# A change to a kernel

A Trainium2 kernel in raw Bass. Each change is traced through the code before it is run; then its result is given, and at the end why.

## The inputs

From the reference program:

~~~python
D_MODEL = 1024
BATCH = 1
SEQ = 512
DEPTH = 1
D_MIX = D_MODEL
D_ATT = D_MIX // 2
D_HYENA = D_MIX - D_ATT
DIFF_HEAD_DIM = 64
V_HEAD_DIM = 2 * DIFF_HEAD_DIM
N_DIFF_HEADS = D_ATT // V_HEAD_DIM
N_HYENA_GROUPS = 8
HYENA_GROUP_DIM = D_HYENA // N_HYENA_GROUPS
D_IN = 3 * D_ATT + 3 * D_HYENA
HYENA_SHORT_CONV = 3
HYENA_EMB_DIM = 33
HYENA_FILTER_ORDER = 64
HYENA_DECAY_TARGET = 1e-2
HYENA_FAST_DECAY = 0.3
HYENA_SLOW_DECAY = 1.5
D_FF = 2816
REL_BUCKETS = 32
REL_MAX_DIST = 128
Q_BLOCK = 128
RMS_EPS = 1e-6
kernel_name = "hymba_diffattn_hyena_macaron_encoder"
F32 = jnp.float32
_drawn_inputs = setup_inputs
def setup_inputs(seed: int = 0) -> dict:
    key = jax.random.key(seed)
    ks = iter(jax.random.split(key, 48))
    def nrm(shape, scale):
        return jax.random.normal(next(ks), shape, F32) * scale
    def gain(shape):
        return 1.0 + nrm(shape, 0.02)
    D, L, FO, E = D_MODEL, DEPTH, HYENA_FILTER_ORDER, HYENA_EMB_DIM
    return {
        "x": nrm((BATCH, SEQ, D), 1.0),
        "rel_bias": nrm((REL_BUCKETS, N_DIFF_HEADS), 0.2),
        "ffn1_norm": gain((L, D)),
        "ffn1_w_gate": nrm((L, D, D_FF), D ** -0.5),
        "ffn1_w_up": nrm((L, D, D_FF), D ** -0.5),
        "ffn1_w_down": nrm((L, D_FF, D), D_FF ** -0.5),
        "mix_norm": gain((L, D)),
        "w_in": nrm((L, D, D_IN), D ** -0.5),
        "lambda_q1": nrm((L, DIFF_HEAD_DIM), 0.1),
        "lambda_k1": nrm((L, DIFF_HEAD_DIM), 0.1),
        "lambda_q2": nrm((L, DIFF_HEAD_DIM), 0.1),
        "lambda_k2": nrm((L, DIFF_HEAD_DIM), 0.1),
        "diff_subln": gain((L, V_HEAD_DIM)),
        "hy_conv_w": nrm((L, HYENA_SHORT_CONV, 3 * D_HYENA), HYENA_SHORT_CONV ** -0.5),
        "hy_conv_b": nrm((L, 3 * D_HYENA), 0.02),
        "hy_f_w1": nrm((L, E, FO), E ** -0.5),
        "hy_f_b1": nrm((L, FO), 0.02),
        "hy_f_w2": nrm((L, FO, FO), FO ** -0.5),
        "hy_f_b2": nrm((L, FO), 0.02),
        "hy_f_w3": nrm((L, FO, FO), FO ** -0.5),
        "hy_f_b3": nrm((L, FO), 0.02),
        "hy_f_w4": nrm((L, FO, 2 * D_HYENA), FO ** -0.5),
        "hy_f_freq": gain((L, FO)),
        "hy_bias": nrm((L, D_HYENA), 1.0),
        "hy_out_norm": gain((L, D_HYENA)),
        "w_out": nrm((L, D_MIX, D), D_MIX ** -0.5),
        "ffn2_norm": gain((L, D)),
        "ffn2_w_gate": nrm((L, D, D_FF), D ** -0.5),
        "ffn2_w_up": nrm((L, D, D_FF), D ** -0.5),
        "ffn2_w_down": nrm((L, D_FF, D), D_FF ** -0.5),
        "final_norm": gain((D,)),
    }
def setup_inputs(seed=0):
    import zlib
    import numpy as np
    out = dict(_drawn_inputs(seed))
    spreads = {}
    factors = {'ffn1_norm': 4.617,
     'lambda_k1': 8.0,
     'lambda_q2': 8.0,
     'diff_subln': 7.276,
     'hy_conv_b': 2.856,
     'hy_f_b1': 3.487,
     'hy_f_b2': 3.319,
     'hy_f_b3': 2.706,
     'hy_f_freq': 5.004,
     'hy_out_norm': 5.692,
     'ffn2_norm': 8.0,
     'final_norm': 2.777}
    for name, (base, spread) in spreads.items():
        noise = np.random.default_rng([zlib.crc32(name.encode()), seed]).standard_normal(out[name].shape)
        drawn = base * np.exp(spread * noise) if base else spread * noise
        out[name] = __import__('jax').numpy.asarray(drawn.astype(out[name].dtype))
    for name, factor in factors.items():
        out[name] = (out[name] * factor).astype(out[name].dtype)
    return out
~~~

## The kernel

This version passes the check below. Parts that the changes do not touch are left out, as marked.

~~~python
from contextlib import ExitStack
import math
import numpy as np
import concourse.bass as bass
from concourse import mybir
F32 = mybir.dt.float32
F32R = mybir.dt.float32r
ALU = mybir.AluOpType
ACT = mybir.ActivationFunctionType
AX = mybir.AxisListType
P = 128
D = 1024
S = 512
FF = 2816
KD = D // P
NF = FF // P
NT = S // P
HEADS = 4
DK = 64
NG = 4
# ... lines 21 to 33 left out
N_MIX = N_DOWN1 + 3 * KD
N_OUT = N_MIX + 6 * HEADS
N_FF2 = N_OUT + KD
# ... lines 37 to 47 stand in the diff
COLS = {}
_at = 0
for _name, _n in (("ffn1_norm", KD), ("mix_norm", KD), ("ffn2_norm", KD), ("final_norm", KD),
# ... lines 51 to 58 left out
def build(nc, a, out):
    ctx = ExitStack()
    with ctx:
        def sem(name):
            return ctx.enter_context(nc.semaphore(name))
# ... lines 64 to 66 left out
        def place(name, shape, dt=F32, at=None):
            size = 4 * int(np.prod(shape[1:]))
            if at is None:
                at = top[0]
                top[0] += (size + 31) // 32 * 32
            t = nc.alloc_sbuf_tensor_at(name, shape, dt, offset=at)
            return t, at
        resid, _ = place("resid", [P, KD, S])
        x_hi, x_hi_at = place("x_hi", [P, KD, S], F32R)
        x_lo, x_lo_at = place("x_lo", [P, KD, S], F32R)
        raw, _ = place("raw", [P, RAW, 8, P])
        w_hi, _ = place("w_hi", [P, SPLIT, 8, P], F32R)
        w_lo, _ = place("w_lo", [P, SPLIT, 8, P], F32R)
        ident, _ = place("ident", [P, P])
        ones, _ = place("ones", [P, P])
        halves, _ = place("halves", [P, P])
        cols, _ = place("cols", [P, NCOLS])
        eps, _ = place("eps", [P, 1])
        rinv, _ = place("rinv", [P, S])
        ssq, _ = place("ssq", [P, S])
        lam_in, _ = place("lam_in", [P, 4, DK])
        lam, _ = place("lam", [P, 8])
        mix_r, _ = place("mix_r", [P, 48])
        soft, _ = place("soft", [P, 8])
        mlp_c, _ = place("mlp_c", [FO, 4])
        cos_t, _ = place("cos_t", [P, NT, FQ])
        sin_t, _ = place("sin_t", [P, NT, FQ])
        cos_i, _ = place("cos_i", [P, 2, S])
        sin_i, _ = place("sin_i", [P, 2, S])
        act3, _ = place("act3", [FO, S])
        silu, silu_at = place("silu", [P, 2, S])
        mlp_u, tmp2_at = place("mlp_u", [FO, S])
        mlp_k, _ = place("mlp_k", [FO, S])
        _, vec_at = place("vec_room", [P, 2, S])
        hid_at = top[0]
        h_hi, _ = place("h_hi", [P, NF, S], F32R)
        h_lo, _ = place("h_lo", [P, NF, S], F32R)
# ... lines 104 to 107 left out
        hdiff, _ = place("hdiff", [P, NT, S])
# ... lines 109 to 111 left out
        k_t, _ = place("k_t", [P, S])
        v_t, _ = place("v_t", [P, S])
        v_nat, _ = place("v_nat", [P, NT, P])
        attn, attn_at = place("attn", [P, NT, S])
        attn_t, attn_t_at = place("attn_t", [P, NT, S])
        att_o, att_o_at = place("att_o", [P, HEADS, S])
        zpad, _ = place("zpad", [P, 3, 520])
        x0c, _ = place("x0c", [P, NG, S])
        vx, _ = place("vx", [P, NG, S])
        vx_nat, vx_nat_at = place("vx_nat", [P, NT, S])
        assert top[0] <= end
        sq, _ = place("sq", [P, 2, S], at=silu_at)
        logit, _ = place("logit", [P, 2, S], at=silu_at)
        prob, _ = place("prob", [P, 2, S], at=tmp2_at)
        conv, _ = place("conv", [P, 2, S], at=vec_at)
        vec, _ = place("vec", [HEADS, 2 * S], at=vec_at)
        decay, _ = place("decay", [P, NT, S], at=attn_at)
        decay_b, _ = place("decay_b", [P, S], at=attn_t_at)
        w4, _ = place("w4", [FO, 2 * D_HY], at=att_o_at)
        spec_p, _ = place("spec_p", [P, NT, S], at=attn_at)
        spec_q, _ = place("spec_q", [P, NT, S], at=attn_t_at)
# ... lines 133 to 139 stand in the diff
        x_nat, _ = place("x_nat", [P, NT, D], at=hid_at)
        late_at = hid_at + 4 * (2 * NF - 7) * S
        z_t, _ = place("z_t", [EMB, S], at=late_at)
        w1, _ = place("w1", [EMB, FO], at=late_at + 4 * S)
        w2, _ = place("w2", [FO, FO], at=late_at + 4 * (S + FO))
        act_a, _ = place("act_a", [FO, 2, S], at=late_at + 4 * 2 * S)
        w3, _ = place("w3", [FO, FO], at=late_at + 4 * 4 * S)
        rel, _ = place("rel", [BUCKETS, HEADS], at=late_at + 4 * (4 * S + FO))
        onehot, _ = place("onehot", [BUCKETS, 2 * S], at=late_at + 4 * 5 * S)
        ma_hi, _ = place("ma_hi", [P, HEADS, S], F32R, at=q_t_at)
        ma_lo, _ = place("ma_lo", [P, HEADS, S], F32R, at=tmp2_at)
        mh_hi, _ = place("mh_hi", [P, NG, S], F32R, at=attn_at)
        mh_lo, _ = place("mh_lo", [P, NG, S], F32R, at=attn_t_at)
        squares, _ = place("squares", [P, HEADS, S], at=x_hi_at)
        squares_h, _ = place("squares_h", [P, NG, S], at=x_lo_at)
        x_fin, _ = place("x_fin", [P, KD, S], at=x_lo_at)
        o_nat, _ = place("o_nat", [P, NT, D], at=x_hi_at)
        rcol, _ = place("rcol", [P, 8], at=silu_at)
        bank = [ctx.enter_context(nc.psum_tensor(f"bank{i}", [P, S], F32)) for i in range(8)]
        vec_dram = nc.dram_tensor("vec_dram", [HEADS, 2 * S], F32, kind="Internal").ap()
        raw_landed = [sem(f"raw_landed{i}") for i in range(RAW)]
        w_hi_made, w_split, w_used = sem("w_hi_made"), sem("w_split"), sem("w_used")
        x_landed = [sem(f"x_landed{k}") for k in range(4)]
        gain_landed = sem("gain_landed")
        ident_landed, cols_landed, mlp_landed, lam_landed, dft_landed, late_landed, filt_landed = (
            sem(n) for n in ("ident_landed", "cols_landed", "mlp_landed", "lam_landed",
                             "dft_landed", "late_landed", "filt_landed"))
        vec_stored, stored = sem("vec_stored"), sem("stored")
        bias_landed = [sem(f"bias_landed{i}") for i in range(2)]
        consts_set, halves_zero, pads_set = sem("consts_set"), sem("halves_zero"), sem("pads_set")
        x_turned, resid_set, resid_sq, ssq_added, x_hi_made, x_split = (
            sem(n) for n in ("x_turned", "resid_set", "resid_sq", "ssq_added", "x_hi_made", "x_split"))
        ssq_summed, root_made, rinv_made = sem("ssq_summed"), sem("root_made"), sem("rinv_made")
        gate_scaled, gate_act, up_scaled, h_made, h_hi_made, h_split = (
            sem(n) for n in ("gate_scaled", "gate_act", "up_scaled", "h_made", "h_hi_made", "h_split"))
        mlp_sum, mlp_arg, mlp_act, vec_sum, vec_set = (
            sem(n) for n in ("mlp_sum", "mlp_arg", "mlp_act", "vec_sum", "vec_set"))
        lam_dot, lam_exp = sem("lam_dot"), sem("lam_exp")
        filt_sum, filt_read, filt_set = sem("filt_sum"), sem("filt_read"), sem("filt_set")
        proj_read, score_sum, logit_set, max_set, prob_set, attn_set = (
            sem(n) for n in ("proj_read", "score_sum", "logit_set", "max_set", "prob_set", "attn_set"))
        v_turned, v_set, attn_turned, attn_t_set, pv_sum, att_o_set = (
# ... lines 182 to 187 stand in the diff
        mix_wide = sem("mix_wide")
        mix_sq, mix_col_sum, mix_root, mix_inv, mix_spread, mix_scaled, mix_hi_made, mix_split = (
            sem(n) for n in ("mix_sq", "mix_col_sum", "mix_root", "mix_inv", "mix_spread", "mix_scaled",
                             "mix_hi_made", "mix_split"))
        fin_set, fin_turned, fin_nat_even, col_sum, col_root, out_scaled = (
            sem(n) for n in ("fin_set", "fin_turned", "fin_nat_even", "col_sum", "col_root", "out_scaled"))
        fin_nat_odd = sem("fin_nat_odd")
        dve_chain = sem("dve_chain")
        def wait(eng, s, count):
            if not (isinstance(count, int) and count <= 0):
                eng.wait_ge(s, count)
# ... lines 199 to 205 left out
        N_STAGE = [0, N_DOWN1, N_OUT, N_DOWN2]
# ... lines 207 to 209 left out
        def _(sp):
            def load(src, kb, n0, stride=0, i=0):
                slot = n0 % RAW
                wait(sp, w_split, number(n0 - RAW + 1, stride, i))
# ... lines 214 to 216 left out
                sp.dma_start(dst, src).then_inc(raw_landed[slot], 16)
            def others():
                sp.dma_start(z_t[:], a["c_z"]).then_inc(mlp_landed, 16)
                sp.dma_start(w1[:], a["hy_f_w1"][0]).then_inc(mlp_landed, 16)
                with nc.allow_non_contiguous_dma(reason="columns of constants"):
# ... lines 222 to 225 left out
                    for name, key in (("mix_norm", "mix_norm"), ("ffn2_norm", "ffn2_norm"),
                                      ("conv_b", "hy_conv_b"), ("hy_bias", "hy_bias"), ("hy_out_norm", "hy_out_norm"),
                                      ("subln", "diff_subln")):
                        src = a[key].rearrange("o (k p) -> p (o k)", p=P)
                        sp.dma_start(cols[:, COLS[name]:COLS[name] + src.shape[1]], src).then_inc(cols_landed, 16)
# ... lines 231 to 276 left out
            for t in range(NT):
                wait(sp, out_scaled, t + 1)
# ... lines 279 to 281 left out
        def _(pool):
# ... lines 283 to 289 left out
            def squares(s):
                wait(pool, ssq_summed, s)
                nc.gpsimd.memset(ssq[:], 0.0).then_inc(ssq_added, 1)
                with pool.Fori(0, KD // 2) as i:
                    for b in range(2):
                        pool.wait_ge(resid_sq, number(KD * s + b + 1, 2, i))
                        pool.wait_ge(ssq_added, number((KD + 1) * s + b + 1, 2, i))
                        nc.gpsimd.tensor_tensor(ssq[:], ssq[:], sq[:, b, :], ALU.add).then_inc(ssq_added, 1)
# ... lines 298 to 303 left out
            nc.gpsimd.memset(zpad[:], 0.0).then_inc(pads_set, 1)
            for h in range(HEADS):
# ... lines 306 to 311 stand in the diff
        def _(act):
            act.dma_start(ident[:], a["c_ident"]).then_inc(ident_landed, 16)
# ... lines 314 to 316 left out
            def split(kb, n0, stride=0, i=0):
                slot, half = n0 % RAW, n0 % SPLIT
                act.wait_ge(raw_landed[slot], number(16 * (n0 // RAW + 1), 16 * stride // RAW, i))
                wait(act, w_used, number(n0 - SPLIT + 1, stride, i))
                nc.scalar.copy(w_hi[:, half, 0:kb, :], raw[:, slot, 0:kb, :]).then_inc(w_hi_made, 1)
            def resid_block(s, j, stride=0, i=0):
                at = number(j, stride, i)
                act.wait_ge(resid_set, number(KD * s + j + 1, stride, i))
                wait(act, ssq_added, number((KD + 1) * s + j, stride, i))
# ... lines 326 to 335 left out
            def gate_up(ffn, n_first, i, first=False):
                for b in range(2):
# ... lines 338 to 346 left out
                    wait(act, h_made, number(f0 - 1, 2, i))
# ... lines 348 to 375 left out
            def exps(h, qb):
                for c in range(2):
                    n = 2 * (NT * h + qb) + c
                    act.wait_ge(max_set, n + 1)
                    wait(act, attn_set, NT * h + qb)
                    nc.scalar.activation(prob[:, c, :], logit[:, c, :], ACT.Exp, bias=soft[:, c:c + 1],
                                         scale=-1.0, accum_out=soft[:, 2 + c:3 + c]).then_inc(prob_set, 1)
            def tap(h, m):
                act.wait_ge(proj_read, 6 * h + 3 + m + 1)
                if m:
                    wait(act, vx_set, h)
# ... lines 387 to 393 left out
            def attended(h):
                for kt in range(NT):
                    act.wait_ge(attn_turned, NT * h + kt + 1)
                    nc.scalar.copy(attn_t[:, kt, :], bank[4 + kt % 2][:]).then_inc(attn_t_set, 1)
                act.wait_ge(pv_sum, h + 1)
                nc.scalar.copy(att_o[:, h, :].rearrange("p (t q) -> p t q", t=NT), back_to_front(bank[6][:])).then_inc(att_o_set, 1)
            for h in range(HEADS):
# ... lines 401 to 409 left out
                split(8, n + 2)
                if h:
                    turned_values(h - 1)
                    attended(h - 1)
                split(8, n + 3)
                act.wait_ge(v_turned, h + 1)
                nc.scalar.copy(v_nat[:], bank[7][:].rearrange("p (t c) -> p t c", t=NT)).then_inc(v_set, 1)
                split(8, n + 4)
                exps(h, 0)
                split(8, n + 5)
                exps(h, 1)
                tap(h, 0)
                split(8, n + 6)
                exps(h, 2)
                tap(h, 1)
            def mix_square(k):
                act.wait_ge(att_o_set if k < 4 else hy_o_set, k % 4 + 1)
                src, dst = (att_o, squares) if k < 4 else (hy_o, squares_h)
                nc.scalar.activation(dst[:, k % 4, :], src[:, k % 4, :], ACT.Square).then_inc(mix_sq, 1)
# ... lines 429 to 435 stand in the diff
                act.wait_ge(mix_inv, 3)
                few = mix_r[:, 16 + 8 * g:24 + 8 * g]
                nc.scalar.copy(squares_h[:, g, :].rearrange("p (c w) -> p c w", w=64),
                               bass.AP(few.tensor, few.offset, [few.ap[0], [1, 8], [0, 64]])).then_inc(mix_wide, 1)
            def mix_hi(k):
                act.wait_ge(mix_scaled, k + 1)
                dst, gain = (ma_hi[:, k, :], col("subln")) if k < 4 else (mh_hi[:, k - 4, :], col("hy_out_norm", k - 4))
                src = att_o[:, k, :] if k < 4 else hy_o[:, k - 4, :]
                nc.scalar.activation(dst, src, ACT.Copy, scale=gain).then_inc(mix_hi_made, 1)
            exps(3, 3)
            tap(3, 2)
            def kernel_even(k):
                act.wait_ge(kern_sum, k + 1)
                nc.scalar.copy(sig[:, k, :], bank[2 * (k % 2)][:]).then_inc(kern_even, 1)
            def forward_even(f):
                for k in range(2):
                    act.wait_ge(dft_sum, 4 * f + 2 * k + 1)
                    nc.scalar.copy(even[:, 2 * f + k, :], bank[FORWARD_BANKS[f][2 * k]][:]).then_inc(spec_even, 1)
            split(8, N_OUT + 1)
            kernel_even(0)
            for k in range(3):
                mix_square(k)
# ... lines 458 to 484 stand in the diff
                        resid_block(2, 2 * pair)
                        resid_block(2, 2 * pair + 1)
# ... lines 487 to 498 left out
        def _(dve):
            links = [0]
            def link(ins):
                links[0] += 1
                ins.then_inc(dve_chain, 1)
                dve.wait_ge(dve_chain, links[0])
            def split(kb, n0, stride=0, i=0):
                slot, half = n0 % RAW, n0 % SPLIT
                dve.wait_ge(w_hi_made, number(n0 + 1, stride, i))
                nc.vector.tensor_tensor(w_lo[:, half, 0:kb, :], raw[:, slot, 0:kb, :],
                                        w_hi[:, half, 0:kb, :].bitcast(F32), ALU.subtract).then_inc(w_split, 1)
            def resid_add(s, j, stride=0, i=0):
                at = number(j, stride, i)
                per = PER_BLOCK[s]
                if s == 2:
                    dve.wait_ge(w_used, N_OUT + OUT_DONE[j // 2] + 1)
# ... lines 515 to 518 left out
                if s == 2:
                    ins = nc.vector.tensor_tensor(resid[:, at, :], resid[:, at, :], acc, ALU.add)
                else:
                    ins = nc.vector.scalar_tensor_tensor(resid[:, at, :], acc, 0.5, resid[:, at, :], ALU.mult, ALU.add)
                ins.then_inc(resid_set, 1)
            def resid_split(s, j, stride=0, i=0):
                at = number(j, stride, i)
                dve.wait_ge(x_hi_made, number(KD * s + j + 1, stride, i))
                nc.vector.scalar_tensor_tensor(x_lo[:, at, :], resid[:, at, :], cols[:, bass.ds(at + COLS[GAIN[s]], 1)],
                                               x_hi[:, at, :].bitcast(F32), ALU.mult, ALU.subtract).then_inc(x_split, 1)
# ... lines 529 to 619 left out
            def project(h, m, dst):
                n = 6 * h + m
                dve.wait_ge(w_used, N_MIX + n + 1)
                src, r = bank[n % 2][:], rinv[:]
                if m == 0:
                    src, r = (x.rearrange("p (t q) -> p t q", t=NT) for x in (src, r))
                    dst = back_to_front(dst)
                nc.vector.tensor_tensor(dst, src, r, ALU.mult).then_inc(proj_read, 1)
            def filters(t):
# ... lines 629 to 633 left out
                nc.vector.tensor_tensor(back, b, decay_b[:] if t == 0 else decay[:, t, :], ALU.mult).then_inc(filt_read, 1)
                dve.wait_ge(filt_read, 2 * t + 2)
                nc.vector.tensor_tensor(hsum[:, t, :], hdiff[:, t, :], back, ALU.add).then_inc(filt_set, 1)
                nc.vector.tensor_tensor(hdiff[:, t, :], hdiff[:, t, :], back, ALU.subtract).then_inc(filt_set, 1)
            def logits(h, qb):
                if qb == 0:
                    dve.wait_ge(bias_landed[h % 2], 16 * (h // 2 + 1))
                for c in range(2):
                    n = 2 * (NT * h + qb) + c
                    dve.wait_ge(score_sum, n + 1)
                    wait(dve, prob_set, n - 1)
                    near = bias[:, h % 2, (NT - 1 - qb) * P:(NT - 1 - qb) * P + S]
                    nc.vector.scalar_tensor_tensor(logit[:, c, :], bank[2 + c][:], -(DK ** -0.5), near,
                                                   ALU.mult, ALU.subtract).then_inc(logit_set, 1)
# ... lines 648 to 651 left out
            def combine(h, qb):
# ... lines 653 to 658 left out
                nc.vector.scalar_tensor_tensor(attn[:, qb, :], prob[:, 0, :], soft[:, 4:5], prob[:, 1, :],
                                               ALU.mult, ALU.add).then_inc(attn_set, 1)
# ... lines 661 to 665 left out
            def values(h):
                taps(h, 2)
                nc.vector.tensor_tensor(vx[:, h, :], conv[:, 0, :], conv[:, 1, :], ALU.mult).then_inc(vx_set, 1)
            dve.wait_ge(pads_set, 1)
            for h in range(HEADS):
# ... lines 671 to 681 left out
                split(8, n + 2)
                project(h, 0, q_t[:])
                split(8, n + 3)
# ... lines 685 to 688 left out
                project(h, 1, k_t[:])
                project(h, 2, v_t[:])
                logits(h, 0)
                split(8, n + 4)
                combine(h, 0)
                logits(h, 1)
                split(8, n + 5)
                project(h, 3, zpad[:, 0, 1:S + 1])
                combine(h, 1)
                taps(h, 0)
                logits(h, 2)
                split(8, n + 6)
# ... lines 701 to 708 stand in the diff
                at, n = ((0, 12), (12, 4), (16, 32))[part]
                dve.wait_ge(mix_root, part + 1)
                nc.vector.reciprocal(mix_r[:, at:at + n], mix_r[:, at:at + n]).then_inc(mix_inv, 1)
            def mix_scale(k):
                dve.wait_ge(mix_spread, k + 1)
                dst = att_o[:, k, :] if k < 4 else hy_o[:, k - 4, :]
                nc.vector.scalar_tensor_tensor(dst, dst, (1.0 - LAMBDA_INIT) if k < 4 else 1.0, bank[MIX_BANK[k]][:],
                                               ALU.mult, ALU.mult).then_inc(mix_scaled, 1)
            def mix_lo(k):
                dve.wait_ge(mix_hi_made, k + 1)
                src, hi, lo, gain = ((att_o[:, k, :], ma_hi[:, k, :], ma_lo[:, k, :], col("subln")) if k < 4 else
                                     (hy_o[:, k - 4, :], mh_hi[:, k - 4, :], mh_lo[:, k - 4, :], col("hy_out_norm", k - 4)))
# ... lines 721 to 726 stand in the diff
                                                    bank[LONG_BANKS[g]][:].rearrange("p (r m) -> p m r", r=2),
                                                    ALU.mult, ALU.add))
                nc.vector.tensor_tensor(hy_o[:, g, :], hy_o[:, g, :], x0c[:, g, :], ALU.mult).then_inc(hy_o_set, 1)
            def kernel_spectrum(k):
                dve.wait_ge(kern_even, k + 1)
                f = k % 2
                evens, odd = sig[:, k, :], bank[2 * f + 1]
                dst = kern_p if k < 2 else kern_q
                nc.vector.tensor_tensor(dst[:, f, :], evens, odd[:], ALU.add)
                x, y = (evens, odd[:]) if k < 2 else (odd[:], evens)
                ins = nc.vector.tensor_tensor(dst[:, 2 + f, :], x, y, ALU.subtract)
                if k == 2:
                    link(ins)
                    ins = nc.vector.tensor_copy(kern_q[0:1, 2, :], odd[0:1, :])
                ins.then_inc(kern_set, 1)
            kernel_spectrum(0)
            split(8, N_OUT + 1)
# ... lines 744 to 753 stand in the diff
            mix_invert(1)
            mix_scale(3)
            mix_lo(3)
            dve.wait_ge(kern_set, 5)
            def mult(dst, x, y):
                return nc.vector.tensor_tensor(dst, x, y, ALU.mult)
            for f in range(2):
                cos_even, sin_even = even[:, 2 * f, :], even[:, 2 * f + 1, :]
                cos_odd, sin_odd = (bank[FORWARD_BANKS[f][k]] for k in (1, 3))
                near_a, far_a, near_b, far_b = (sig[:, i, :] for i in range(4))
                near_p, far_p, near_q, far_q = kern_p[:, f, :], kern_p[:, 2 + f, :], kern_q[:, f, :], kern_q[:, 2 + f, :]
                dve.wait_ge(spec_even, 2 * f + 1)
                dve.wait_ge(dft_sum, 4 * f + 2)
                nc.vector.tensor_tensor(near_a, cos_even, cos_odd[:], ALU.add)
# ... lines 768 to 773 stand in the diff
                    link(ins)
                    nc.vector.tensor_copy(sig[0:1, 2, :], even[0:1, 1, :])
# ... lines 776 to 793 stand in the diff
                    link(ins)
                    nc.vector.tensor_copy(sig[0:1, 0, :], prod[0:1, 0, :])
                    ins = nc.vector.tensor_copy(sig[0:1, 1, :], prod[0:1, 2, :])
# ... lines 797 to 826 stand in the diff
                        for j in (2 * pair, 2 * pair + 1):
                            resid_add(2, j)
# ... lines 829 to 836 left out
            link(nc.vector.reciprocal(rcol[:, 4:8], rcol[:, 0:4]))
# ... lines 838 to 843 left out
            for t in range(NT):
                nc.vector.tensor_scalar(o_nat[:, t, :], o_nat[:, t, :], rcol[:, 4 + t:5 + t], None, ALU.mult).then_inc(out_scaled, 1)
        @block.tensor
        def _(pe):
            def tile(dst, operand, n0, stride=0, i=0, first=True, last=True, ready=None):
                half = n0 % SPLIT
                pe.wait_ge(w_split, number(n0 + 1, stride, i))
# ... lines 851 to 863 left out
            def gate_up(ffn, n_first, i, first=False, other=None):
                for b in range(2):
                    f0 = NF * ffn + b
                    n = n_first + 2 * b
                    wait(pe, h_split, number(f0 - 1, 2, i))
# ... lines 869 to 874 left out
            def down(s, i, first=False):
                for j in range(4):
                    pe.wait_ge(resid_set, number(KD * s + j - 1, 4, i))
# ... lines 878 to 881 left out
            def mlp(k):
                src = (z_t[:], act_a[:, 0, :], act_a[:, 1, :])[k]
                if k == 0:
                    pe.wait_ge(mlp_landed, 16 * 8)
                wait(pe, mlp_act, k)
                nc.tensor.matmul(bank[6][0:FO, :], (w1, w2, w3)[k][:], src, start=True, stop=True).then_inc(mlp_sum, 1)
            pe.wait_ge(ident_landed, 16)
            for j in range(KD):
                if j % 2 == 0:
                    pe.wait_ge(x_landed[j // 2], 16)
                wait(pe, resid_set, j - 3)
# ... lines 893 to 907 left out
            def project(h, m):
                n = 6 * h + m
                wait(pe, proj_read, n - 1)
                tile(bank[n % 2][:], x_ops, N_MIX + n, ready=(x_split, KD) if n == 0 else None)
            def scores(h, qb):
                for c in range(2):
                    wait(pe, logit_set, 2 * (NT * h + qb) + c - 1)
# ... lines 915 to 919 left out
            def turn_values(h):
                pe.wait_ge(vx_set, h + 1)
                pe.wait_ge(v_set, min(h + 1, HEADS))
# ... lines 923 to 925 left out
            def attend(h):
                pe.wait_ge(attn_set, NT * (h + 1))
                def turn(kt):
                    wait(pe, attn_t_set, NT * h + kt - 1)
# ... lines 930 to 935 left out
                wait(pe, att_o_set, h)
                for kt in range(NT):
                    pe.wait_ge(attn_t_set, NT * h + kt + 1)
# ... lines 939 to 942 left out
            for h in range(HEADS):
# ... lines 944 to 947 left out
                if h == 0:
                    pe.wait_ge(filt_landed, 16 * 3)
                    pe.wait_ge(root_made, 2)
                    for t in range(NT):
                        wait(pe, filt_read, 2 * (t - 1))
# ... lines 953 to 959 left out
                pe.wait_ge(proj_read, 6 * h + 2)
                scores(h, 0)
                pe.wait_ge(proj_read, 6 * h + 3)
                wait(pe, vx_nat_set, h)
                wait(pe, filt_read, 2 * NT)
# ... lines 965 to 967 left out
                project(h, 3)
                scores(h, 1)
                project(h, 4)
                scores(h, 2)
                project(h, 5)
                scores(h, 3)
            def col_sums(k):
                pe.wait_ge(mix_sq, k + 1)
                for t in range(NT):
                    if k < 4:
                        ins = nc.tensor.matmul(bank[7][:, 4 * k + t:4 * k + t + 1], squares[:, k, t * P:(t + 1) * P], ones[:, 0:1],
# ... lines 979 to 985 stand in the diff
                if k < 4:
# ... lines 987 to 999 stand in the diff
                        cs = mix_r[:, 4 * k + t:4 * k + t + 1].to_broadcast([P, P])
                    else:
                        cs = squares_h[:, k - 4, t * P:(t + 1) * P]
                    ins = nc.tensor.matmul(dst[:, t * P:(t + 1) * P], cs, ident[:], start=True, stop=True)
                ins.then_inc(mix_spread, 1)
            pe.wait_ge(dft_landed, 16 * 4)
            pe.wait_ge(filt_set, 2 * NT)
            def kernel_sums(k):
# ... lines 1008 to 1017 stand in the diff
            for h in range(3):
# ... lines 1019 to 1032 stand in the diff
            ins.then_inc(kern_sum, 1)
            pe.wait_ge(vx_nat_set, NG)
            col_sums(3)
# ... lines 1036 to 1041 stand in the diff
                                               start=t == 0, stop=t == 1)
                    ins.then_inc(dft_sum, 1)
                    if between and k == 2:
# ... lines 1045 to 1051 stand in the diff
                                                   spec[:, 2 * f + parity, g * P:(g + 1) * P],
                                                   table[:, f, parity * FQ:(parity + 1) * FQ],
                                                   start=(f, k, parity) == (0, 0, 0), stop=(f, k, parity) == (1, 1, 1))
                        if f == 1 and k == 1:
                            ins.then_inc(long_sum, 1)
            forward(0, between=lambda: spread(3))
            pe.wait_ge(mix_scaled, HEADS)
# ... lines 1059 to 1074 stand in the diff
                    ins = nc.tensor.matmul(dst, w_lo[:, half, 2 * k + jj, :], hi[:, k, :], start=False,
# ... lines 1076 to 1095 stand in the diff
            down(3, 0, first=True)
            down(3, 1)
            pe.wait_ge(resid_set, 4 * KD)
# ... lines 1099 to 1160 left out
~~~

## The check

Each version is built for the chip and then run in the instruction-level simulator with its race detector on. The run must end, and the outputs must be finite and agree with the reference within bounds. A version can fail by a data race, a semaphore race, a deadlock, NaN or inf, wrong values, a read of memory that it has not written, or a refusal by the build. The simulator fills memory that was never written with NaN and refuses most reads of bytes that still belong to an earlier tile.

## Change 1, to the kernel above

~~~diff
--- before.py
+++ after.py
@@ -37,11 +37,11 @@
 N_DOWN2 = N_FF2 + 2 * NF
 N_END = N_DOWN2 + 3 * KD
 assert all(n % RAW == 0 for n in (N_DOWN1, N_MIX, N_OUT, N_FF2, N_DOWN2, N_END))
-MIX_BANK = (4, 5, 4, 3, 1, 4, 5, 1)
+MIX_BANK = (4, 5, 4, 3, 5, 4, 5, 4)
 X_BANKS = (3, 4, 5, 6)
-OUT_TILES = [(0, 0), (0, 1), (1, 0), (1, 1), (0, 2), (1, 2), (0, 3), (1, 3)]
+OUT_TILES = [(0, 0), (0, 1), (0, 2), (1, 0), (1, 1), (1, 2), (0, 3), (1, 3)]
 OUT_DONE = [OUT_TILES.index((1, pair)) for pair in range(4)]
-OUT_BANKS = [(2, 3), (6, 7), (4, 5), (2, 3)]
+OUT_BANKS = [(3, 6), (2, 7), (0, 1), (4, 5)]
 FQ = S // 2
 FORWARD_BANKS = [(0, 1, 4, 5), (6, 7, 3, 2)]
 LONG_BANKS = (0, 1, 4, 5)
@@ -133,7 +133,7 @@
         prod, _ = place("prod", [P, 8, S], at=hsum_at)
         sig, _ = place("sig", [P, 4, S], at=x_lo_at)
         even, _ = place("even", [P, 4, S], at=x_hi_at)
-        row0, _ = place("row0", [1, 2, S], at=silu_at)
+        row0, _ = place("row0", [1, 3, S], at=silu_at)
         hy_o, _ = place("hy_o", [P, NG, S], at=hsum_at + 4 * NT * S)
         kern_p, _ = place("kern_p", [P, NT, S], at=x_hi_at + 4 * 4 * S)
         kern_q, _ = place("kern_q", [P, NT, S], at=x_lo_at + 4 * 4 * S)
@@ -182,6 +182,8 @@
             sem(n) for n in ("v_turned", "v_set", "attn_turned", "attn_t_set", "pv_sum", "att_o_set"))
         tap_set, conv_set, vx_set, vx_turned, vx_nat_set = (
             sem(n) for n in ("tap_set", "conv_set", "vx_set", "vx_turned", "vx_nat_set"))
+        prod_set, prod_read, spec_q_set, pool_chain = (
+            sem(n) for n in ("prod_set", "prod_read", "spec_q_set", "pool_chain"))
         kern_even, spec_even = sem("kern_even"), sem("spec_even")
         kern_sum, kern_set, dft_sum, spec_read, spec_set, long_sum, hy_o_set = (
             sem(n) for n in ("kern_sum", "kern_set", "dft_sum", "spec_read", "spec_set", "long_sum", "hy_o_set"))
@@ -306,6 +308,34 @@
                 wait(pool, logit_set, 2 * NT * (h - 1))
                 toeplitz = bass.AP(vec_dram.tensor, vec_dram.offset + h * 2 * S, [[1, P], [1, bias_w]])
                 pool.dma_start(bias[:, h % 2, :], toeplitz).then_inc(bias_landed[h % 2], 16)
+            def own(ins):
+                chain[0] += 1
+                ins.then_inc(pool_chain, 1)
+                pool.wait_ge(pool_chain, chain[0])
+            chain = [0]
+            add_or_mult = nc.gpsimd.tensor_tensor
+            for f in range(2):
+                pool.wait_ge(prod_set, 2 * f + 1)
+                if f == 0:
+                    add_or_mult(row0[:, 0, :], sig[0:1, 2, :], kern_q[0:1, 2, :], ALU.mult)
+                    own(add_or_mult(row0[:, 1, :], sig[0:1, 3, :], kern_q[0:1, 0, :], ALU.mult))
+                    own(add_or_mult(row0[:, 0, :], row0[:, 0, :], row0[:, 1, :], ALU.add))
+                near, far = even[:, 2 * f, :], even[:, 2 * f + 1, :]
+                add_or_mult(near, prod[:, 4, :], prod[:, 5, :], ALU.add)
+                ins = add_or_mult(far, prod[:, 6, :], prod[:, 7, :], ALU.add)
+                ins.then_inc(prod_read, 1)
+                pool.wait_ge(prod_read, 2 * f + 1)
+                if f == 0:
+                    pool.wait_ge(prod_set, 2)
+                    add_or_mult(row0[:, 2, :], prod[0:1, 1, :], prod[0:1, 3, :], ALU.subtract).then_inc(prod_read, 1)
+                add_or_mult(spec_q[:, 2 * f, :], near, far, ALU.subtract)
+                ins = add_or_mult(spec_q[:, 2 * f + 1, :], near, far, ALU.add)
+                if f == 0:
+                    own(ins)
+                    pool.wait_ge(prod_read, 2)
+                    nc.gpsimd.tensor_copy(spec_q[0:1, 0, :], row0[:, 2, :])
+                    ins = nc.gpsimd.tensor_copy(spec_q[0:1, 1, :], row0[:, 0, :])
+                ins.then_inc(spec_q_set, 1)
             squares(2)
             squares(3)
         @block.scalar
@@ -429,7 +459,7 @@
             def mix_rms(part):
                 act.wait_ge(mix_col_sum, (3, 4, 8)[part])
                 at, n = ((0, 12), (12, 4), (16, 32))[part]
-                src = bank[0][:, 0:n] if part == 2 else bank[7][:, at:at + n]
+                src = bank[4][:, 0:n] if part == 2 else bank[7][:, at:at + n]
                 nc.scalar.activation(mix_r[:, at:at + n], src, ACT.Sqrt, bias=eps[:],
                                      scale=1.0 / (64 if part == 2 else P)).then_inc(mix_root, 1)
             def mix_widen(g):
@@ -458,27 +488,28 @@
             kernel_even(1)
             mix_rms(0)
             kernel_even(2)
+            attended(3)
+            mix_square(3)
             mix_hi(0)
             mix_hi(1)
-            attended(3)
-            mix_hi(2)
-            mix_square(3)
             turned_values(3)
             kernel_even(3)
+            mix_hi(2)
             mix_rms(1)
             forward_even(0)
             mix_hi(3)
             forward_even(1)
+            split(8, N_OUT + 2)
+            split(8, N_OUT + 3)
             for k in range(4, 8):
                 mix_square(k)
             mix_rms(2)
             for g in range(NG):
                 mix_widen(g)
-            split(8, N_OUT + 2)
+            split(8, N_OUT + 4)
             for k in range(4, 8):
                 mix_hi(k)
-            split(8, N_OUT + 3)
-            for n in range(3, KD):
+            for n in range(4, KD):
                 split(8, N_OUT + n + 1)
                 for pair in range(4):
                     if n == (OUT_DONE[pair] + 1 if pair < 3 else KD - 1):
@@ -701,8 +732,8 @@
                 project(h, 4, zpad[:, 1, 1:S + 1])
                 combine(h, 2)
                 taps(h, 1)
+            project(3, 5, zpad[:, 2, 1:S + 1])
             logits(3, 3)
-            project(3, 5, zpad[:, 2, 1:S + 1])
             combine(3, 3)
             values(3)
             def mix_invert(part):
@@ -721,6 +752,8 @@
                 nc.vector.scalar_tensor_tensor(lo, src, gain, hi.bitcast(F32), ALU.mult, ALU.subtract).then_inc(mix_split, 1)
             def long_out(g):
                 dve.wait_ge(long_sum, g + 1)
+                if g == 0:
+                    dve.wait_ge(prod_read, 3)
                 by_parity = "p (m r) -> p m r"
                 link(nc.vector.scalar_tensor_tensor(hy_o[:, g, :].rearrange(by_parity, r=2), vx[:, g, :].rearrange(by_parity, r=2),
                                                     col("hy_bias", g),
@@ -744,10 +777,12 @@
             kernel_spectrum(1)
             mix_invert(0)
             kernel_spectrum(2)
-            for k in range(3):
+            for k in range(2):
                 mix_scale(k)
                 mix_lo(k)
             kernel_spectrum(3)
+            mix_scale(2)
+            mix_lo(2)
             dve.wait_ge(kern_sum, 5)
             dve.wait_ge(kern_set, 4)
             nc.vector.tensor_copy(kern_q[0:1, 0, :], bank[6][0:1, :]).then_inc(kern_set, 1)
@@ -768,6 +803,8 @@
                 nc.vector.tensor_tensor(far_a, cos_even, cos_odd[:], ALU.subtract)
                 dve.wait_ge(spec_even, 2 * f + 2)
                 dve.wait_ge(dft_sum, 4 * f + 4)
+                if f:
+                    dve.wait_ge(prod_read, 2)
                 nc.vector.tensor_tensor(near_b, sin_even, sin_odd[:], ALU.add)
                 ins = nc.vector.tensor_tensor(far_b, sin_odd[:], sin_even, ALU.subtract)
                 if f == 0:
@@ -776,18 +813,15 @@
                     ins = nc.vector.tensor_copy(sig[0:1, 3, :], sin_odd[0:1, :])
                 ins.then_inc(spec_read, 1)
                 dve.wait_ge(spec_read, f + 1)
+                mult(prod[:, 4, :], near_a, near_q)
+                mult(prod[:, 5, :], near_b, near_p)
+                mult(prod[:, 6, :], far_a, far_q)
+                mult(prod[:, 7, :], far_b, far_p).then_inc(prod_set, 1)
                 mult(prod[:, 0, :], near_a, near_p)
                 mult(prod[:, 1, :], near_b, near_q)
                 mult(prod[:, 2, :], far_a, far_p)
-                ins = mult(prod[:, 3, :], far_b, far_q)
-                if f == 0:
-                    mult(row0[:, 0, :], sig[0:1, 2, :], kern_q[0:1, 2, :])
-                    ins = mult(row0[:, 1, :], sig[0:1, 3, :], kern_q[0:1, 0, :])
-                link(ins)
-                mult(prod[:, 4, :], near_a, near_q)
-                mult(prod[:, 5, :], near_b, near_p)
-                mult(prod[:, 6, :], far_a, far_q)
-                link(mult(prod[:, 7, :], far_b, far_p))
+                mult(prod[:, 3, :], far_b, far_q).then_inc(prod_set, 1)
+                dve.wait_ge(prod_set, 2 * f + 2)
                 nc.vector.tensor_tensor(near_a, prod[:, 0, :], prod[:, 1, :], ALU.subtract)
                 ins = nc.vector.tensor_tensor(far_a, prod[:, 2, :], prod[:, 3, :], ALU.subtract)
                 if f == 0:
@@ -797,30 +831,22 @@
                 link(ins)
                 nc.vector.tensor_tensor(spec_p[:, 2 * f, :], near_a, far_a, ALU.add)
                 nc.vector.tensor_tensor(spec_p[:, 2 * f + 1, :], near_a, far_a, ALU.subtract).then_inc(spec_set, 1)
-                nc.vector.tensor_tensor(near_b, prod[:, 4, :], prod[:, 5, :], ALU.add)
-                link(nc.vector.tensor_tensor(far_b, prod[:, 6, :], prod[:, 7, :], ALU.add))
-                nc.vector.tensor_tensor(spec_q[:, 2 * f, :], near_b, far_b, ALU.subtract)
-                ins = nc.vector.tensor_tensor(spec_q[:, 2 * f + 1, :], near_b, far_b, ALU.add)
-                if f == 0:
-                    link(ins)
-                    nc.vector.tensor_tensor(spec_q[0:1, 0, :], prod[0:1, 1, :], prod[0:1, 3, :], ALU.subtract)
-                    ins = nc.vector.tensor_tensor(spec_q[0:1, 1, :], row0[:, 0, :], row0[:, 1, :], ALU.add)
-                ins.then_inc(spec_set, 1)
-                dve.wait_ge(spec_set, 2 * f + 2)
+                dve.wait_ge(spec_set, f + 1)
+            split(8, N_OUT + 2)
             for g in range(NG):
                 long_out(g)
+            split(8, N_OUT + 3)
             mix_invert(2)
             mix_scale(4)
             mix_scale(5)
-            split(8, N_OUT + 2)
             mix_lo(4)
             mix_scale(6)
             mix_lo(5)
             mix_scale(7)
             mix_lo(6)
             mix_lo(7)
-            split(8, N_OUT + 3)
-            for n in range(3, KD):
+            split(8, N_OUT + 4)
+            for n in range(4, KD):
                 split(8, N_OUT + n + 1)
                 for pair in range(4):
                     if n == (OUT_DONE[pair] + 1 if pair < 3 else KD - 1):
@@ -979,7 +1005,7 @@
                                                start=True, stop=True)
                     else:
                         at = 8 * (k - 4) + 2 * t
-                        ins = nc.tensor.matmul(bank[0][:, at:at + 2], squares_h[:, k - 4, t * P:(t + 1) * P],
+                        ins = nc.tensor.matmul(bank[4][:, at:at + 2], squares_h[:, k - 4, t * P:(t + 1) * P],
                                                halves[:, 0:P:64], start=True, stop=True)
                 ins.then_inc(mix_col_sum, 1)
             def spread(k):
@@ -987,13 +1013,14 @@
                     pe.wait_ge(mix_inv, 1 if k < 3 else 2)
                     if k == 2:
                         pe.wait_ge(mix_scaled, 1)
-                    pe.wait_ge(attn_t_set, NT * 3)
+                    pe.wait_ge(attn_t_set, NT * HEADS)
                     if k == 3:
                         pe.wait_ge(kern_set, 4)
                 else:
                     pe.wait_ge(mix_wide, k - 3)
-                    pe.wait_ge(hy_o_set, min(k - 2, 4))
-                    wait(pe, mix_scaled, k - 2 if k == 7 else 0)
+                    pe.wait_ge(mix_root, 3)
+                    if k > 5:
+                        pe.wait_ge(mix_scaled, k - 1)
                 dst = bank[MIX_BANK[k]]
                 for t in range(NT):
                     if k < 4:
@@ -1008,10 +1035,11 @@
                 f = k % 2
                 table, filt = (cos_t, hsum) if k < 2 else (sin_t, hdiff)
                 for t in range(NT):
+                    if k == 0 and t % 2 == 0:
+                        pe.wait_ge(proj_read, 6 * HEADS - 1 + t // 2)
                     ins = nc.tensor.matmul(bank[2 * f + t // 2][:], table[:, t, f * P:(f + 1) * P], filt[:, t, :],
                                            start=t % 2 == 0, stop=t % 2 == 1)
                 ins.then_inc(kern_sum, 1)
-            pe.wait_ge(proj_read, 6 * HEADS)
             kernel_sums(0)
             pe.wait_ge(logit_set, 2 * NT * HEADS)
             kernel_sums(1)
@@ -1019,14 +1047,14 @@
                 col_sums(h)
             pe.wait_ge(kern_set, 1)
             kernel_sums(2)
-            for h in range(3):
-                spread(h)
-            pe.wait_ge(mix_scaled, 3)
             attend(3)
+            spread(0)
+            spread(1)
             pe.wait_ge(mix_root, 1)
             turn_values(3)
             pe.wait_ge(kern_set, 2)
             kernel_sums(3)
+            spread(2)
             pe.wait_ge(att_o_set, HEADS)
             for t in range(2):
                 ins = nc.tensor.matmul(bank[6][0:1, :], sin_t[:, t, 0:1], hsum[:, t, :], start=t == 0, stop=t == 1)
@@ -1036,6 +1064,8 @@
             pe.wait_ge(kern_set, 3)
             def forward(f, between=None):
                 for k, table in enumerate((cos_t, cos_t, sin_t, sin_t)):
+                    if f == 0 and k == 2:
+                        pe.wait_ge(mix_scaled, 3)
                     for t in range(2):
                         tb = 2 * (k % 2) + t
                         ins = nc.tensor.matmul(bank[FORWARD_BANKS[f][k]][:], table[:, tb, f * P:(f + 1) * P], vx_nat[:, tb, :],
@@ -1045,7 +1075,7 @@
                         between()
             def inverse(f):
                 for k, (spec, table) in enumerate(((spec_p, cos_i), (spec_q, sin_i))):
-                    pe.wait_ge(spec_set, 2 * f + k + 1)
+                    pe.wait_ge((spec_set, spec_q_set)[k], f + 1)
                     for g in range(NG):
                         for parity in range(2):
                             ins = nc.tensor.matmul(bank[LONG_BANKS[g]][:, parity * FQ:(parity + 1) * FQ],
@@ -1059,16 +1089,13 @@
             pe.wait_ge(mix_root, 2)
             pe.wait_ge(kern_set, 5)
             forward(1)
-            inverse(0)
-            inverse(1)
-            pe.wait_ge(spec_read, 2)
             def out_half(n, jj):
                 part, pair = OUT_TILES[n]
                 hi, lo = ((ma_hi, ma_lo), (mh_hi, mh_lo))[part]
                 half = n % SPLIT
                 dst = bank[OUT_BANKS[pair][jj]][:]
                 for k in range(4):
-                    if n == (0, 2)[part]:
+                    if n == (0, 3)[part]:
                         pe.wait_ge(mix_split, 4 * part + k + 1)
                     nc.tensor.matmul(dst, w_hi[:, half, 2 * k + jj, :], hi[:, k, :], start=part == 0 and k == 0, stop=False)
                     nc.tensor.matmul(dst, w_hi[:, half, 2 * k + jj, :], lo[:, k, :], start=False, stop=False)
@@ -1076,20 +1103,32 @@
                                            stop=part == 1 and k == 3)
                 if jj:
                     ins.then_inc(w_used, 1)
-            for n in range(KD):
+            pe.wait_ge(w_split, N_OUT + 1)
+            pe.wait_ge(spec_even, 4)
+            out_half(0, 0)
+            out_half(0, 1)
+            inverse(0)
+            pe.wait_ge(w_split, N_OUT + 2)
+            pe.wait_ge(spec_read, 2)
+            out_half(1, 0)
+            inverse(1)
+            out_half(1, 1)
+            pe.wait_ge(w_split, N_OUT + 3)
+            pe.wait_ge(hy_o_set, 1)
+            out_half(2, 0)
+            for k in range(4, 8):
+                col_sums(k)
+            pe.wait_ge(hy_o_set, 4)
+            out_half(2, 1)
+            for k in range(4, 8):
+                spread(k)
+            for n in range(3, KD):
                 pe.wait_ge(w_split, N_OUT + n + 1)
-                if n == 4:
+                if n == 6:
                     pe.wait_ge(mix_scaled, 8)
-                if n == 6:
-                    pe.wait_ge(resid_set, 2 * KD + 4)
                 out_half(n, 0)
-                if n == 0:
-                    for k in range(4, 8):
-                        col_sums(k)
                 out_half(n, 1)
-                if n == 0:
-                    for k in range(4, 8):
-                        spread(k)
+            pe.wait_ge(resid_set, 2 * KD + 6)
             gate_up(1, N_FF2, 0, first=True)
             with pe.Fori(1, NF // 2) as i:
                 gate_up(1, N_FF2, i)
~~~

### Trace

1. The diff, in order.
 - Constants: `MIX_BANK` (spreads 4 to 7 on 5,4,5,4), `OUT_TILES`, `OUT_BANKS` (3,6),(2,7),(0,1),(4,5).
 - `row0` grows from [1,2,S] to [1,3,S] at `silu_at`.
 - New semaphores: `prod_set`, `prod_read`, `spec_q_set`, `pool_chain`.
 - Pool block: computes `spec_q` from `prod` 4..7, using `even` and `row0` as scratch.
 - ACT: `mix_rms(2)` reads bank 4; `attended(3)`, `mix_square(3)`, `mix_hi` and splits N_OUT+2..4 are moved.
 - DVE: `project(3,5)` before `logits(3,3)`; `long_out(0)` waits `prod_read` 3; `mix_scale(2)` moved; products reordered; `spec_q` code removed; splits moved.
 - PE: `col_sums` 4..7 into bank 4; `spread` waits; `kernel_sums(0)` waits; `attend(3)` earlier; a `forward` wait; `inverse` waits two semaphores; output tiles 0 and 1 interleaved with the inverse, tile 2 with `col_sums`.

2. `prod_set`. DVE increments after `prod[:, 7, :]` and again after `prod[:, 3, :]`. Counts are 1,2 for f=0 and 3,4 for f=1. Pool waits 1 then 2 for f=0, and 3 for f=1. DVE itself waits 2 and 4. `prod_read` goes 1 (far add), 2 (`row0[:, 2, :]`), 3 (far add of f=1), and Pool waits 1 and 3 itself. The counts agree.

3. Does DVE overwrite what Pool still reads? In f=1, `near_b` (sig 2) and `far_b` (sig 3) are written after `dve.wait_ge(prod_read, 2)`. That count lies behind Pool's reads of sig 2 and 3, of prod 4..7 and of rows prod 1 and 3. `near_a` and `far_a` are sig 0 and 1, which Pool never reads. `hy_o` lies on prod 4..7, and `long_out(0)` waits `prod_read` 3. All closed.

4. Pool scratch `even[:, 2 * f, :]`, `even[:, 2 * f + 1, :]`. DVE's reads of these slots precede `prod_set` 2f+1. ACT's f=1 copies go to slots 2 and 3, and Pool touches those only after `prod_set` 3, behind `spec_even` 4. The later `x_hi` writes follow `w_used`, which follows `inverse(1)` and so `spec_q_set` 2. Closed. Pool reads only SBUF and fp32, so the operands are legal. `own` separates the dependent ops on partition 0.

5. Where does the third slot of `row0` lie? `row0` is 3 × 512 × 4 = 6144 bytes from `silu_at`. `silu` is [P,2,S], or 4096 bytes, a multiple of 32. The next placement is `mlp_u, tmp2_at = place("mlp_u", [FO, S])`, so `tmp2_at = silu_at + 4096`. `row0[:, 2, :]` is therefore partition 0, bytes `tmp2_at` to `tmp2_at + 2048`. Is anything live there? `prob` and `mlp_u` are finished. But `ma_lo` is `place("ma_lo", [P, HEADS, S], F32R, at=tmp2_at)`, so `ma_lo[:, 0, :]` is exactly those bytes on all partitions.

6. Liveness of `ma_lo[:, 0, :]`. DVE writes it in `mix_lo(0)`, inside `for k in range(2)`, before `kernel_spectrum(3)` and the whole spectrum loop. Pool writes `row0[:, 2, :]` after `pool.wait_ge(prod_set, 2)`, which comes later in DVE order. PE reads `lo[:, k, :]` with k=0 in the part-0 tiles n = 0, 1, 2 and 6. So Pool's write lands between the write of the low half and its uses. Nothing rewrites `ma_lo[:, 0, :]`.

7. Is Pool's write ordered with PE's first read? Before `out_half(0, 0)` PE waits `w_split` N_OUT+1 and `spec_even` 4, and inside it `mix_split` 1..4, one per k. `w_split` N_OUT+1 and those `mix_split` counts come from DVE before or around the mix of the heads. `spec_even` 4 comes from ACT after `dft_sum` 7. None of these follows Pool. The first PE wait that does is `spec_q_set` 1 in `inverse(0)`, after both halves of tile 0. In the other direction Pool waits only for `prod_set` 2, whose DVE chain needs `dft_sum` 4 and `spec_even` 2 and no output tile. The two accesses are unordered, a data race on partition 0. Tiles 1, 2 and 6 read after `spec_q_set` 1, so they certainly take a spectrum row as the low part of channel 0.

8. Banks of the output tiles. Tile 0 uses banks 3 and 6, the even sums of `forward(1)`, released by `spec_even` 4. Bank 3 also held `spread(3)`, released by `mix_scaled` HEADS. Tile 1 uses 2 and 7, read by DVE as odd sums and released by `spec_read` 2. Tile 2 writes bank 0 after `hy_o_set` 1 and bank 1 after `hy_o_set` 4. Closed.

9. `col_sums(4)` now writes `bank[4]`. `LONG_BANKS` is (0, 1, 4, 5), so bank 4 is read by `long_out(2)`. The waits: `pe.wait_ge(hy_o_set, 1)`, then `mix_sq` 5. ACT's `mix_square(4)` waits `hy_o_set` 1 only. `w_split` N_OUT+3 comes from `split(8, N_OUT + 2)`, issued on DVE before the `long_out` loop. The wait for `hy_o_set` 4 stands after `col_sums`. So PE may write columns 0..7 of bank 4 with `start=True` while `long_out(2)`, due only by `hy_o_set` 3, has not read them. In the old code bank 0 was the bank of `long_out(0)`, covered by `hy_o_set` 1. The Trainium skill page on PSUM says a TensorE write and a VectorE access to one bank and quadrant must be kept apart by a semaphore. This is a second unordered pair.

10. `spread` 4..7. `spread(4)` in bank 5 follows `hy_o_set` 4; `spread(5)` in bank 4 follows `mix_root` 3, after ACT read the sums. `spread(6)` waits `mix_scaled` 5 and `spread(7)` waits 6, which free banks 5 and 4. Closed.

11. Deadlock through the moved parts. `attend(3)` needs `attn_set` 16, given by `combine(3, 3)`. ACT's `attended(3)` follows `kernel_even(2)`, fed by `kernel_sums(2)` just before. `spread(0)` and `spread(1)` need `attn_t_set` 16 and `mix_inv` 1, both reachable. `mix_hi(0)` and `mix_hi(1)` need `mix_scaled` 2, given before `kernel_spectrum(3)`. `turned_values(3)` and `kernel_even(3)` follow PE order. `mix_hi(2)` needs `mix_scaled` 3, after `kernel_spectrum(3)` and `spread(2)`. `forward(0)` k=2 needs the same. No cycle appears in the printed lines.

12. `kernel_sums(0)`: t=0 writes bank 0 after `proj_read` 23, and t=2 writes bank 1 after 24. Projection 22 used bank 0 and 23 used bank 1, so both are free. `project(3, 5)` before `logits(3, 3)` matches PE's order of `project(h, 5)` and `scores(h, 3)`.

13. Weighing. The overlap of `row0[:, 2, :]` with live `ma_lo[:, 0, :]` is certain, and its first pair, Pool write against PE read in tile 0, has no ordering. The bank 4 pair in step 9 is an independent race. On a chip wrong values would also follow from tiles 1, 2 and 6, but the race detector sees the first pair before them. No deadlock or build refusal was found. The forecast is a data race, with wrong values as the alternative.

Verdict before the run: it fails with a data race (chance of passing: 3 in 100).

### Result

The version failed with a data race.

~~~text
RaceCondition: Single-core race (core 0)
WRITE(row0_105) without proper synchronization with prior op READ(ma_lo_118) which is PE instruction #2431, but this WRITE is only synchronized with PE instructions through #2409.
Prior Instruction I-4905 :  PE Matmult out=[dt.float32@bank6_set:[[512, 128], [1, 512]]] in=[dt.float32r@ma_lo_118_set:[[2048, 128], [1, 512]], dt.float32r@w_hi_53_set+128:[[2048, 128], [1, 128]]] start_tensor_calc=False stop_tensor_calc=False tile_size=(128, 128) tile_position=(0, 0) 
Current Instruction I-617 :  PL TensorTensor wait:S[prod_set]>=2 out=[dt.float32@row0_105_set+1024:[[1536, 1], [1, 512]]] in=[dt.float32@prod_102_set+512:[[4096, 1], [1, 512]], dt.float32@prod_102_set+1536:[[4096, 1], [1, 512]]] op=AluOpType.subtract  update:S[prod_read]++1
~~~

## Trying a fix

Step 5 found it: the WRITE at row0_105+1024 is `row0[:, 2, :]`, on `ma_lo[:, 0, :]`, read by PE #2431. Slot 1, free after Pool's `own` sum, can hold the difference. Step 9's bank 4 pair also needs `hy_o_set` 3 before `col_sums`.

~~~diff
--- before.py
+++ after.py
@@ -134,5 +134,5 @@
         sig, _ = place("sig", [P, 4, S], at=x_lo_at)
         even, _ = place("even", [P, 4, S], at=x_hi_at)
-        row0, _ = place("row0", [1, 3, S], at=silu_at)
+        row0, _ = place("row0", [1, 2, S], at=silu_at)
         hy_o, _ = place("hy_o", [P, NG, S], at=hsum_at + 4 * NT * S)
         kern_p, _ = place("kern_p", [P, NT, S], at=x_hi_at + 4 * 4 * S)
@@ -328,5 +328,5 @@
                 if f == 0:
                     pool.wait_ge(prod_set, 2)
-                    add_or_mult(row0[:, 2, :], prod[0:1, 1, :], prod[0:1, 3, :], ALU.subtract).then_inc(prod_read, 1)
+                    add_or_mult(row0[:, 1, :], prod[0:1, 1, :], prod[0:1, 3, :], ALU.subtract).then_inc(prod_read, 1)
                 add_or_mult(spec_q[:, 2 * f, :], near, far, ALU.subtract)
                 ins = add_or_mult(spec_q[:, 2 * f + 1, :], near, far, ALU.add)
@@ -334,5 +334,5 @@
                     own(ins)
                     pool.wait_ge(prod_read, 2)
-                    nc.gpsimd.tensor_copy(spec_q[0:1, 0, :], row0[:, 2, :])
+                    nc.gpsimd.tensor_copy(spec_q[0:1, 0, :], row0[:, 1, :])
                     ins = nc.gpsimd.tensor_copy(spec_q[0:1, 1, :], row0[:, 0, :])
                 ins.then_inc(spec_q_set, 1)
@@ -1117,4 +1117,5 @@
             pe.wait_ge(hy_o_set, 1)
             out_half(2, 0)
+            pe.wait_ge(hy_o_set, 3)
             for k in range(4, 8):
                 col_sums(k)
~~~

`row0` again ends at `tmp2_at`, and its slot 1 is rewritten only after `own` has waited for the sum that reads it. No semaphore count changes. The added `hy_o_set` 3 comes from DVE's `long_out(2)`, which needs no column sum, so no cycle arises. The remaining risk is a second fault behind the first, likely in the bank reuse of the output tiles or in left-out lines such as `gate_up`. Chance of passing: 82 in 100.

The patched version passed the check.

The run confirms that the patched version passes the check; it was not run on a chip. The patch cures the fault: no write of `row0` reaches `ma_lo`. It keeps Pool's part of the change and gives up only the third slot and the overlap of `col_sums(4)` and `col_sums(5)` with the last reads of bank 4. No run repaired `row0` and left out the `hy_o_set` 3 wait, so the pass does not prove its need.

## Why change 1 failed

The rule comes from the message: a write must be ordered with prior reads of the same bytes. Before the change `row0` had two slots, 4096 bytes, and ended where `ma_lo` begins, so its writes needed no order with the output tiles.

By the code a chip would be harmed: tiles 1, 2 and 6 would multiply a spectrum row, as the low half of channel 0 of head 0, with the high half of the weights, whichever way tile 0 falls (not run).

The trace in hindsight. The forecast of the trace was right. Step 5 decided it by adding the bytes, and step 7 found the unordered pair.

Step 6 is false in "lands between the write of the low half and its uses": in the reported run a tile 0 use came first, as step 7 allows. Step 7 is false in "Pool waits only for `prod_set` 2": Pool's queue also waits `prod_set` 1, `pool_chain` and `prod_read` 1, none of which follows tile 0.

Step 2 is incomplete in "Pool waits 1 and 3 itself": for f = 0 Pool also waits `prod_read` 2 before the copies into `spec_q`. Its own subtraction supplies that count, so the counts still agree.

Step 11 leans on left-out lines for `turned_values(3)`. The run of the failing version stopped at the first race and gave no verdict on step 9's. The code supports that race, for `col_sums(4)` and also for `col_sums(5)`, and the patched version closes it. The pass of the patched version also supports the absence of a deadlock.

To carry over. When a change enlarges a buffer placed at a fixed address over another, add its new end in bytes, list every tensor that holds bytes it now covers, and check that their lifetimes are kept apart by waits. When sums move to another PSUM bank, recount the wait for that bank's last reader.
